# A change to a kernel

A Trainium2 kernel in Tile. Each change is traced through the code before it is run; then its result is given, and at the end why.

## The inputs

From the reference program:

~~~python
D_MODEL = 2048
BATCH = 1
SEQ = 512
DEPTH = 1
GRID_W = 64
MIX_DIM = D_MODEL
CONV_DIM = MIX_DIM // 2
NA_HEADS = 16
NA_HEAD_DIM = 64
NA_DIM = NA_HEADS * NA_HEAD_DIM
CONV_K = 31
WIN_H = 8
WIN_W = 16
IN_COLS = 2 * CONV_DIM + 3 * NA_DIM
D_FF = 5632
FFN_K = 3
EPS = 1e-6
kernel_name = "hybrid_conformer_conv_natten_convffn"
_drawn_inputs = setup_inputs
def setup_inputs(seed: int = 0) -> dict:
    key = jax.random.key(seed)
    ks = jax.random.split(key, 18)
    L = DEPTH
    def nrm(k, shape, scale):
        return jax.random.normal(k, shape, jnp.float32) * scale
    return {
        "x": nrm(ks[0], (BATCH, SEQ, D_MODEL), 1.0),
        "attn_norm_g": 1.0 + nrm(ks[1], (L, D_MODEL), 0.02),
        "w_in": nrm(ks[2], (L, D_MODEL, IN_COLS), D_MODEL ** -0.5),
        "conv_dw_w": nrm(ks[3], (L, CONV_K, CONV_DIM), CONV_K ** -0.5),
        "conv_dw_b": nrm(ks[4], (L, CONV_DIM), 0.02),
        "conv_ln_g": 1.0 + nrm(ks[5], (L, CONV_DIM), 0.02),
        "conv_ln_b": nrm(ks[6], (L, CONV_DIM), 0.02),
        "rpb": nrm(ks[7], (L, NA_HEADS, 2 * WIN_H - 1, 2 * WIN_W - 1), 0.1),
        "conv_out_g": 1.0 + nrm(ks[8], (L, CONV_DIM), 0.02),
        "na_out_g": 1.0 + nrm(ks[9], (L, NA_DIM), 0.02),
        "w_out": nrm(ks[10], (L, MIX_DIM, D_MODEL), MIX_DIM ** -0.5),
        "ffn_norm_g": 1.0 + nrm(ks[11], (L, D_MODEL), 0.02),
        "w_up": nrm(ks[12], (L, D_MODEL, 2 * D_FF), D_MODEL ** -0.5),
        "ffn_dw_w": nrm(ks[13], (L, FFN_K, 2 * D_FF), FFN_K ** -0.5),
        "ffn_dw_b": nrm(ks[14], (L, 2 * D_FF), 0.02),
        "w_down": nrm(ks[15], (L, D_FF, D_MODEL), D_FF ** -0.5),
        "final_norm_g": 1.0 + nrm(ks[16], (D_MODEL,), 0.02),
    }
def setup_inputs(seed=0):
    import zlib
    import numpy as np
    out = dict(_drawn_inputs(seed))
    spreads = {}
    factors = {'conv_dw_b': 2.711,
     'conv_ln_g': 4.234,
     'conv_ln_b': 4.912,
     'conv_out_g': 5.575,
     'na_out_g': 5.259,
     'ffn_norm_g': 5.03,
     'ffn_dw_b': 5.051,
     'final_norm_g': 2.902}
    for name, (base, spread) in spreads.items():
        noise = np.random.default_rng([zlib.crc32(name.encode()), seed]).standard_normal(out[name].shape)
        drawn = base * np.exp(spread * noise) if base else spread * noise
        out[name] = __import__('jax').numpy.asarray(drawn.astype(out[name].dtype))
    for name, factor in factors.items():
        out[name] = (out[name] * factor).astype(out[name].dtype)
    return out
~~~

## The kernel

This version passes the check below.

~~~python
from contextlib import ExitStack, contextmanager, nullcontext
import numpy as np
import concourse.bass as bass
import concourse.tile as tile
from concourse import mybir
from concourse.masks import make_identity
from concourse._compat import with_exitstack
F32 = mybir.dt.float32
F32R = mybir.dt.float32r
AF = mybir.ActivationFunctionType
ALU = mybir.AluOpType
AX = mybir.AxisListType
P = 128
D = 2048
S = 512
GW = 64
CONV = 1024
HEADS = 16
DH = 64
NA = 1024
CK = 31
WH = 8
WW = 16
FF = 5632
EPS = 1e-6
KD = D // P
NC_ = CONV // P
NP_ = HEADS // 2
NF = FF // P
U = 8
PAD = CK // 2
BLK = 16
NB = GW // BLK
HG = 8
KEYS = ((0, 0), (1, 0), (1, 1), (0, 2))
WITHIN = ((0, 1, 2, 3), (1, 0, 3, 2))
H = S // 2
NK = NF // 2
KEEP = 4
NT = 75
NR = 9
AHEAD = 3
FAR = 8
NW = 4
WARM = 11
SOONER = 100
TAPS = 4
NEG = -1.0e30
TURN = (3, 2, 4, 5, 1, 0, 6)
FIRST = (3, 2, 5, 0)
TURN2 = (3, 0, 4, 1, 2, 6, 5)
Q = D // 2 // S
TAIL = 4
ROW = 2048
ORDER = "aaaqqaqaaaqqaqqq"
NORM_AT = 5
LATER = (5, 6)
RA_AFTER = 5
PCOLS = [("g1", KD), ("dww", NC_ * CK), ("dwb", NC_), ("lng", NC_), ("lnb", NC_), ("cog", NC_),
         ("nag", NC_), ("g2", KD), ("fww", 2 * NF * 3), ("fwb", 2 * NF)]
POFF = {}
_o = 0
for _n, _w in PCOLS:
    POFF[_n] = _o
    _o += _w
NPAR = _o
@with_exitstack
def layer(ctx: ExitStack, tc: tile.TileContext, xT, xn, w_0, w_in, w_out, w_up, w_down, par, tab, g3, out):
    nc = tc.nc
    consts = ctx.enter_context(tc.tile_pool(name="consts", bufs=1))
    wpool = ctx.enter_context(tc.tile_pool(name="w", bufs=3))
    tp = ctx.enter_context(tc.tile_pool(name="t", bufs=NT))
    sm = ctx.enter_context(tc.tile_pool(name="sm", bufs=2))
    dram = ctx.enter_context(tc.tile_pool(name="dram", bufs=1, space=bass.MemoryType.DRAM))
    psm = ctx.enter_context(tc.tile_pool(name="psm", bufs=3, space=bass.MemoryType.PSUM))
    psa = ctx.enter_context(tc.tile_pool(name="psa", bufs=1, space=bass.MemoryType.PSUM))
    @contextmanager
    def shifted(by):
        at = tc.cur_priority
        tc.cur_priority = max(at + by, 0)
        yield
        tc.cur_priority = at + (tc.cur_priority - max(at + by, 0))
    def t2(name, dt=F32):
        return tp.tile([P, S], dt, tag="t2k", name=name)
    def t4(shape, name):
        return wpool.tile(shape, F32, tag="raw", name=name, bufs=NR)
    prm = consts.tile([P, NPAR], F32, name="prm")
    g1 = consts.tile([P, KD], F32, name="g1")
    nc.scalar.dma_start(g1, par[:, :KD])
    cuts = (0, 1, 2, 4, 8, 12, 16)
    first = []
    for k0, k1 in zip(cuts[:3], cuts[1:4]):
        first.append(t2("we")[:, :2 * (k1 - k0) * P])
        nc.scalar.dma_start(first[-1], w_0[:, 2 * k0 * P:2 * k1 * P])
    def pc(name, i):
        o = POFF[name] + i
        return prm[:, o:o + 1]
    ones_r = consts.tile([P, P], F32R, name="ones")
    ones = ones_r.bitcast(F32)
    nc.vector.memset(ones, 1.0)
    idle = t2("idle")
    nc.scalar.activation(idle[:, :1], ones[:, :1], AF.Sqrt)
    ps = psm.tile([P, S], F32, tag="mm", name="warm")
    for _ in range(WARM):
        nc.tensor.matmul(ps[:, :P], ones, ones, start=True, stop=True)
    ident = consts.tile([P, P], F32, name="ident")
    make_identity(nc, ident)
    def raw_unit(src, n):
        raw = t4([P, U * P], "raw")
        return raw, nc.sync.dma_start(raw[:, :n], src)
    def parts(raw, n):
        hi = wpool.tile([P, U * P], F32R, tag="whi", name="whi", bufs=NW)
        lo = wpool.tile([P, U * P], F32R, tag="wlo", name="wlo", bufs=NW)
        with tc.issue_after(copies.pop().ins) if copies else nullcontext():
            i = nc.scalar.activation(hi[:, :n], raw[:, :n], AF.Copy)
        j = nc.vector.tensor_sub(lo[:, :n], raw[:, :n], hi[:, :n].bitcast(F32))
        with tc.issue_after(j.ins), shifted(600):
            for _ in range(min(len(taps), TAPS)):
                taps.pop(0)()
        return hi, lo, i, j
    def unit(src, n):
        return parts(raw_unit(src, n)[0], n)[:2]
    tight, taps, copies = [], [], []
    def group(ps, ws, ms, first, last):
        for k, ((hi, _, wk), (mh, ml)) in enumerate(zip(ws, ms)):
            hi = hi[:, wk * P:(wk + 1) * P]
            nc.tensor.matmul(ps, hi, mh, start=first and k == 0, stop=False)
            nc.tensor.matmul(ps, hi, ml, start=False, stop=False)
        for k, ((_, lo, wk), (mh, _)) in enumerate(zip(ws, ms)):
            i = nc.tensor.matmul(ps, lo[:, wk * P:(wk + 1) * P], mh, start=False, stop=last and k == len(ws) - 1)
        return i
    steps, asteps = [], []
    def tick(behind):
        for todo in (steps, asteps):
            while todo:
                try:
                    with tc.issue_after(behind.ins):
                        next(todo[0])
                    break
                except StopIteration:
                    todo.pop(0)
    plan, made = [], []
    def weights():
        at = weights.at
        weights.at += 1
        for i in range(at, min(at + 1 + FAR, len(plan))):
            if i in sums:
                sums.pop(i)()
        while len(made) < min(at + 1 + AHEAD, len(plan)):
            made.append(plan[len(made)]())
        return made[at]
    weights.at = 0
    sums = {}
    A11, A12, A21, A22 = range(4)
    wsum = {c: [dram.tile([P, U * P], F32, name=f"ws{c}_{k}") for k in range(NK)] for c in (1, 2, 4, 6)}
    jobs = [(c, k) for c in (1, 4, 2, 6) for k in range(NK)]
    open_job = []
    def behind(i, ins):
        tc.add_manual_dep(i.ins, ins.ins.name,
                          mybir.DependencyInfo(mybir.DependencyClass.Sync, mybir.DependencyReason.DATA),
                          reason="behind")
    def sum_ahead(ins):
        job = jobs.pop(0) if jobs else None
        if job:
            c, k = job
            a = {1: w_down[k, A22], 2: w_down[k, A21], 4: wsum[1][k], 6: wsum[4][k]}[c]
            behind(nc.gpsimd.dma_start(wsum[c][k], a), ins)
        if open_job:
            c, k = open_job.pop()
            nc.gpsimd.dma_start(wsum[c][k], w_down[k, {1: A21, 2: A11, 4: A11, 6: A12}[c]], accum_op=ALU.add,
                                max_dma_last_dim=ROW)
        if job:
            open_job.append(job)
    def split(src, g, name):
        h, l = t2(name + "h", F32R), t2(name + "l", F32R)
        nc.scalar.activation(h, src, AF.Copy, scale=g)
        nc.vector.scalar_tensor_tensor(l, src, g, h.bitcast(F32), op0=ALU.mult, op1=ALU.subtract)
        return h, l
    def sum_sq(acc, src, first, to=slice(0, S)):
        if first:
            nc.scalar.activation(acc, src, AF.Square)
        else:
            q = t2("sq")[:, to]
            nc.scalar.activation(q, src, AF.Square)
            nc.vector.tensor_add(acc, acc, q)
    def stat():
        if where:
            return psa.tile([P, S], F32, tag="tr", name="st", bufs=2)
        return psa.tile([P, 2, S], F32, tag="sc", name="st")[:, 0]
    where = []
    def root_steps(sums, n, name, bank=None):
        v, r, y = (sm.tile([P, S // P], F32, tag="rs" + c, name="rs" + c) for c in "vry")
        h = sm.tile([P, S // P], F32R, tag="rsh", name="rsh")
        nc.vector.tensor_scalar(v, sums, 1.0 / n, EPS, op0=ALU.mult, op1=ALU.add)
        nc.scalar.activation(r, v, AF.Sqrt)
        nc.vector.tensor_mul(y, r, r)
        nc.vector.tensor_add(y, y, v)
        nc.vector.reciprocal(y, y)
        nc.vector.scalar_tensor_tensor(y, y, 2.0, r, op0=ALU.mult, op1=ALU.mult)
        nc.vector.tensor_copy(h, y)
        nc.vector.tensor_sub(v, y, h.bitcast(F32))
        dg = [t2("dg", F32R) for _ in range(2)]
        for d, x in zip(dg, (h.bitcast(F32), v)):
            for i in range(S // P):
                nc.vector.tensor_scalar(d[:, i * P:(i + 1) * P], ident, x[:, i:i + 1], None, op0=ALU.mult)
        yield
        ps = bank() if bank else stat()
        for i in range(2):
            nc.tensor.matmul(ps, ones_r, dg[i], start=i == 0, stop=i == 1)
        res = t2(name)
        nc.scalar.activation(res, ps, AF.Copy)
        return res
    def rsqrt_steps(acc, n, name, bank=None):
        ps = stat()
        for i in range(S // P):
            nc.tensor.matmul(ps[:, i:i + 1], acc[:, i * P:(i + 1) * P], ones[:, 0:1], start=True, stop=True)
        return (yield from root_steps(ps[:, :S // P], n, name, bank))
    xs, x1 = [], []
    pin = tc.keep_in_program_order
    def split_x(k, x):
        h, l = t2("xh", F32R), t2("xl", F32R)
        pin(nc.scalar.activation(h, x, AF.Copy, scale=g1[:, k:k + 1]))
        pin(nc.vector.scalar_tensor_tensor(l, x, g1[:, k:k + 1], h.bitcast(F32), op0=ALU.mult, op1=ALU.subtract))
        xs.append((h, l))
    def piece(raw, k0, k1):
        if k1 - k0 > 2:
            raw, i = raw_unit(w_0[:, 2 * k0 * P:2 * k1 * P], 2 * (k1 - k0) * P)
            pin(i)
            w = parts(raw, 2 * (k1 - k0) * P)
        else:
            w = t2("weh", F32R)[:, :2 * (k1 - k0) * P], t2("wel", F32R)[:, :2 * (k1 - k0) * P]
            w += nc.scalar.activation(w[0], raw, AF.Copy), nc.vector.tensor_sub(w[1], raw, w[0].bitcast(F32))
        pin(w[2])
        pin(w[3])
        return k0, k1, w[0], w[1]
    pieces, early = [], []
    for k in range(2):
        x = t2("x")
        pin(nc.sync.dma_start(x, xT[0][:, k * S:(k + 1) * S]))
        split_x(k, x)
        pieces.append(piece(first[k], k, k + 1))
    for p, at in ((1, 2), (2, 3), (3, 0), (4, 4), (5, 0), (6, 5), (7, 0)):
        x = t4([P, 2 * S], "x")
        pin(nc.sync.dma_start(x, xT[p]))
        for k in range(2):
            split_x(2 * p + k, x[:, k * S:(k + 1) * S])
        if at:
            pieces.append(piece(first[2] if at == 2 else None, cuts[at], cuts[at + 1]))
    squares = sm.tile([P, S // P, 2], F32, tag="ss", name="ss")
    for u in range(2):
        raw, i = raw_unit(w_in[NC_ + 1, :, u * U * P:(u + 1) * U * P], U * P)
        pin(i)
        for t in range(2 * u, 2 * u + 2):
            for i in range(2):
                x = t4([P, D // 2], "xn")
                pin(nc.sync.dma_start(x, xn[t * P:(t + 1) * P, i * D // 2:(i + 1) * D // 2]))
                if t == 2 * u and i == 0:
                    w = parts(raw, U * P)
                    pin(w[2])
                    pin(w[3])
                    early.append(w[:2])
                pin(nc.scalar.activation(x, x, AF.Square, accum_out=squares[:, t, i:i + 1]))
    last = pin(nc.sync.dma_start(prm, par))
    for i in range(6):
        plan.append(lambda i=i: early[i - 4] if i > 3 else None)
    a_, q_ = iter(range(NC_)), iter(range(NP_))
    for step in ORDER:
        i = next(a_ if step == "a" else q_)
        for n in ((NC_ + i, i) if step == "a" else (2 * NC_ + j * NP_ + i for j in range(3))):
            for u in range(KD // U):
                plan.append(lambda n=n, u=u: unit(w_in[n, :, u * U * P:(u + 1) * U * P], U * P))
    del plan[6:12]
    for half in range(2):
        for d in range(KD):
            plan.append(lambda half=half, d=d: unit(w_out[half, d], U * P))
    rstd, late = [], []
    def stats1():
        for _ in range(3):
            yield
        sums = sm.tile([P, S // P], F32, tag="s1", name="s1")
        nc.vector.tensor_reduce(sums, squares, axis=AX.X, op=ALU.add)
        rstd.append((yield from root_steps(sums, D, "rstd1")))
    steps.append(stats1())
    def project(n):
        ps = psm.tile([P, S], F32, tag="mm", name="pj")
        for u in range(KD // U):
            w = weights()
            m = group(ps, [(*w, k) for k in range(U)], xs[u * U:(u + 1) * U], u == 0, u == KD // U - 1)
            tick(m)
            if weights.at > 6 and weights.at % 2:
                sum_ahead(m)
            while late:
                late.pop()()
        return ps
    ys, ypair = [], []
    def glu(i):
        pg, pv = project(NC_ + i), project(i)
        late.append(lambda: gated(i, pg, pv))
    def first_glu():
        two = [psa.tile([P, S], F32, tag="tr", name="pj", bufs=2) for _ in range(2)]
        for n, (k0, k1, hi, lo) in enumerate(pieces):
            if n > 1:
                weights()
            for k in range(k0, k1):
                for x in range(2):
                    for i, ps in enumerate(two):
                        o = (2 * (k - k0) + i) * P
                        nc.tensor.matmul(ps, hi[:, o:o + P], xs[k][x], start=k == x == 0, stop=False)
            for k in range(k0, k1):
                for i, ps in enumerate(two):
                    o = (2 * (k - k0) + i) * P
                    m = nc.tensor.matmul(ps, lo[:, o:o + P], xs[k][0], start=False, stop=k == KD - 1)
            if n > 1:
                tick(m)
        late.append(lambda: gated(0, *two))
    def gated(i, pg, pv):
        g = t2("gate")
        nc.vector.tensor_mul(g, pg, rstd[0])
        nc.scalar.activation(g, g, AF.Sigmoid)
        nc.vector.tensor_mul(g, g, rstd[0])
        h = t2("ch")
        nc.vector.tensor_mul(h, pv, g)
        if i % 2 == 0:
            ypair.append(t4([P, 2, S], "y"))
        y = ypair[-1][:, i % 2]
        def tap(j):
            o = POFF["dww"] + i * CK + j
            a, b = max(PAD - j, 0), S + min(PAD - j, 0)
            if j == PAD:
                nc.vector.tensor_scalar(y, h, prm[:, o:o + 1], pc("dwb", i), op0=ALU.mult, op1=ALU.add)
            else:
                nc.vector.scalar_tensor_tensor(y[:, a:b], h[:, a + j - PAD:b + j - PAD], prm[:, o:o + 1], y[:, a:b],
                                               op0=ALU.mult, op1=ALU.add)
        taps.extend(lambda j=j: tap(j) for j in [PAD] + [j for j in range(CK) if j != PAD])
        ys.append(y)
    ma, ra = [], []
    def group_a():
        yield
        while taps:
            yield
        acc = t2("acc")
        nc.vector.tensor_add(acc, ys[0], ys[1])
        for i in range(2, NC_):
            nc.vector.tensor_add(acc, acc, ys[i])
        yield
        ps = psa.tile([P, 2, S], F32, tag="sc", name="st")[:, 0]
        nc.tensor.matmul(ps, ones, acc, start=True, stop=True)
        mu = t2("mu")
        nc.vector.tensor_scalar(mu, ps, 1.0 / CONV, None, op0=ALU.mult)
        acc = t2("acc")
        for i in range(NC_):
            nc.vector.tensor_sub(ys[i], ys[i], mu)
            sum_sq(acc, ys[i], i == 0)
        yield
        yield
        r = yield from rsqrt_steps(acc, CONV, "rln")
        acc = t2("acc")
        for i in range(NC_):
            nc.vector.tensor_mul(ys[i], ys[i], r)
            nc.scalar.activation(ys[i], ys[i], AF.Silu, scale=pc("lng", i), bias=pc("lnb", i))
            ma.append(split(ys[i], pc("cog", i), "ma"))
        for i in range(NC_):
            sum_sq(acc, ys[i], i == 0)
        for _ in range(RA_AFTER):
            yield
        ra.append((yield from rsqrt_steps(acc, CONV, "ra",
                                          lambda: psa.tile([P, S], F32, tag="po", name="st"))))
    mb, rb = [], []
    acc_na = t2("accna")
    def grid(t, c0, w):
        return t.rearrange("p (r c) -> p r c", c=GW)[:, :, c0:c0 + w]
    def qkv(p):
        got = []
        for j, nm in enumerate("qkv"):
            ps = project(2 * NC_ + j * NP_ + p)
            if nm == "q":
                t = t2(nm)
                by = "p (r b c) -> p r b c"
                nc.vector.tensor_mul(t.rearrange("p (b r c) -> p r b c", b=NB, r=WH),
                                     ps.rearrange(by, b=NB, r=WH), rstd[0].rearrange(by, b=NB, r=WH))
            else:
                t = t2(nm)
                by = "p (r g c) -> p r g c"
                nc.vector.tensor_mul(t.rearrange("p (g r c) -> p r g c", g=2 * NB, r=WH),
                                     ps.rearrange(by, g=2 * NB, r=WH), rstd[0].rearrange(by, g=2 * NB, r=WH))
            if nm == "k":
                ks = t2("ks")
                at = "p (n s k) -> p n s k"
                for i, by in enumerate((slice(1, NB), slice(0, NB - 1))):
                    nc.scalar.activation(ks.rearrange(at, s=2, k=DH)[:, :NB - 1, i], t.rearrange(at, s=2, k=DH)[:, by, i],
                                         AF.Copy)
                t = t, ks
            got.append(t)
        return got
    def attend(p, q, ks, v):
        hps = [slice(j * DH, (j + 1) * DH) for j in range(2)]
        vt, soft = [], []
        def turned_v():
            ps = psa.tile([P, NB, P], F32, tag="po", name="trv")
            for c in range(NB):
                m = nc.tensor.transpose(ps[:, c, :], v[:, c * P:(c + 1) * P], ident)
                if c:
                    pin(m)
            vt.extend(t2("vt").rearrange("p (c k) -> p c k", c=NB) for _ in range(2))
            nc.scalar.activation(vt[0], ps, AF.Copy)
            for hp, by in zip(hps, (slice(1, NB), slice(0, NB - 1))):
                nc.scalar.activation(vt[1][hp, :NB - 1], ps[hp, by], AF.Copy)
        def scores(b0, both, more=False):
            for i in range(2):
                b = b0 + i
                for j, hp in enumerate(hps):
                    m = nc.tensor.matmul(both[j][:, i, :], q[hp, b * P:(b + 1) * P],
                                         ks[KEYS[b][0]][hp, KEYS[b][1] * P:][:, :2 * P],
                                         start=True, stop=True)
                    if more or i or j:
                        pin(m)
        def softmax(both):
            two = tabs.pop(0)
            for j in range(2):
                tb = two[:, j]
                s = t2("s").rearrange("p (i k) -> p i k", i=2)
                nc.vector.scalar_tensor_tensor(s, both[j], DH ** -0.5, tb, op0=ALU.mult, op1=ALU.add)
                nm = sm.tile([P, 2], F32, tag="nm", name="nm")
                nc.vector.tensor_reduce(nm, s, axis=AX.X, op=ALU.max, negate=True)
                su = sm.tile([P, 2], F32, tag="su", name="su")
                for i in range(2):
                    nc.scalar.activation(s[:, i], s[:, i], AF.Exp, bias=nm[:, i:i + 1], accum_out=su[:, i:i + 1])
                nc.vector.reciprocal(su, su)
                for i in range(2):
                    nc.scalar.activation(s[:, i], s[:, i], AF.Copy, scale=su[:, i:i + 1])
                soft.append(s)
        pts = []
        def turn(two, more=False):
            for j in range(2):
                s, ps = soft.pop(0), two[j]
                for i in range(2):
                    for ch in range(2):
                        m = nc.tensor.transpose(ps[:, 2 * i + ch, :], s[:, i, ch * P:(ch + 1) * P], ident)
                        if more or i or j or ch:
                            pin(m)
        def turned_p(two):
            for ps in two:
                pt = t2("pt").rearrange("p (c k) -> p c k", c=4)
                with shifted(-SOONER):
                    i = nc.scalar.activation(pt, ps, AF.Copy)
                pts.append(pt)
            copies[:] = [i]
        def values(po, b0, more=False):
            for i in range(2):
                b = b0 + i
                for ch in range(2):
                    for j in (1, 0):
                        hp = hps[j]
                        m = nc.tensor.matmul(grid(po, b * BLK, BLK)[hp], vt[KEYS[b][0]][:, KEYS[b][1] + ch, hp],
                                             pts[b0 + j][:, 2 * i + ch, :], start=(ch == 0), stop=(ch == 1))
                        if more or (i, ch, j) != (0, 0, 1):
                            pin(m)
        tabs = []
        def table(b0):
            tb = t4([P, 2, 2, 2 * P], "tab")
            i = nc.sync.dma_start(tb, tab[2 * p:2 * p + 2, :, b0 // 2:b0 // 2 + 2].rearrange("h p k c -> p h k c"))
            if p == 0:
                pin(i)
            tabs.append(tb)
        table(0)
        table(2)
        yield
        both = psa.tile([P, 2, 2, 2 * P], F32, tag="sc", name="sc")
        both = [both[:, j] for j in range(2)]
        more = [psa.tile([P, 2, 2 * P], F32, tag="tr", name="sc", bufs=2) for _ in range(2)]
        turned_v()
        scores(0, both, True)
        scores(2, more, True)
        softmax(both)
        softmax(more)
        for _ in range(4 if p in LATER else 3):
            yield
        both = psa.tile([P, 2, 4, P], F32, tag="sc", name="trp")
        both = [both[:, j] for j in range(2)]
        more = [psa.tile([P, 4, P], F32, tag="tr", name="trp", bufs=2) for _ in range(2)]
        turn(both)
        turn(more, True)
        turned_p(both + more)
        yield
        po = psa.tile([P, S], F32, tag="po", name="po")
        values(po, 0)
        values(po, 2, True)
        ao = t2("ao")
        nc.scalar.activation(ao, po, AF.Copy)
        mb.append(split(ao, pc("nag", p), "mb"))
        sum_sq(acc_na, ao, p == 0)
        yield
    p, n = -1, 0
    for step in ORDER:
        if step == "a":
            if n < 2:
                with tc.issue_after(last.ins):
                    glu(n) if n else first_glu()
            else:
                glu(n)
            n += 1
            continue
        p += 1
        steps.append(attend(p, *qkv(p)))
        if p == NORM_AT:
            asteps.append(group_a())
    x2 = []
    for d in range(KD):
        xk = t2("x2")
        nc.sync.dma_start(xk, xT[d // 2][:, d % 2 * S:(d % 2 + 1) * S])
        x2.append(xk)
    def out_half(m, read):
        for d in range(KD):
            w = weights()
            ps = psm.tile([P, S], F32, tag="mm", name="po2")
            i = group(ps, [(*w, k) for k in range(U)], m, True, True)
            tick(i)
            if d % 3 == 0:
                sum_ahead(i)
            read(d, ps)
    wait = []
    def norm_b():
        rb.append((yield from rsqrt_steps(acc_na, NA, "rna")))
    def read_a(d, ps):
        wait.append((d, ps))
        while ra and wait:
            d, ps = wait.pop(0)
            t = t2("oa")
            nc.vector.tensor_mul(t, ps, ra[0])
            nc.vector.tensor_add(x2[d], x2[d], t)
    steps.append(norm_b())
    assert len(ma) == NC_
    out_half(ma, read_a)
    assert not steps and not asteps and not wait
    acc2 = t2("acc2")
    xt = dram.tile([S // P, P, D], F32, name="xt")
    comb = [[] for _ in range(7)]
    def halves(src, c):
        t = t2("xc", F32R)
        nc.scalar.activation(t[:, :H], src, AF.Copy)
        nc.vector.tensor_sub(t[:, H:], src, t[:, :H].bitcast(F32))
        comb[c].append(t)
    def turned(d):
        ps = psa.tile([P, S // P, P], F32, tag="tr", name="trx", bufs=2)
        for t in range(S // P):
            nc.tensor.transpose(ps[:, t, :], x2[d][:, t * P:(t + 1) * P], ident)
        r = t2("xt").rearrange("p (t k) -> p t k", t=S // P)
        nc.scalar.activation(r, ps, AF.Copy, scale=1.0 if d < KD // 2 else -1.0)
        nc.scalar.dma_start(xt[:, :, d * P:(d + 1) * P].rearrange("t p k -> p t k"), r)
    def after(d, ps):
        t = t2("oa")
        nc.vector.tensor_mul(t, ps, rb[0])
        nc.vector.tensor_add(x2[d], x2[d], t)
        t = t2("b")
        nc.scalar.activation(t, x2[d], AF.Copy, scale=pc("g2", d))
        bs[d % 2] = t[:, :H], t[:, H:]
        if d % 2 == 0:
            return
        (b11, b12), (b21, b22) = bs
        t, u = t2("t"), t2("t")
        t1, t2_, t3, t4_ = t[:, :H], t[:, H:], u[:, :H], u[:, H:]
        halves(b11, 3)
        nc.vector.tensor_sub(t3, b22, b12)
        halves(t3, 2)
        nc.vector.tensor_sub(t1, b11, b12)
        nc.vector.scalar_tensor_tensor(t2_, b22, -1.0, t1, op0=ALU.mult, op1=ALU.subtract)
        halves(t2_, 4)
        halves(b21, 5)
        halves(t1, 1)
        nc.vector.scalar_tensor_tensor(t4_, t2_, -1.0, b21, op0=ALU.mult, op1=ALU.subtract)
        halves(t4_, 0)
        halves(b22, 6)
        for i in (d - 1, d):
            sum_sq(acc2, x2[i], i == 0)
        for i in (d - 2, d - 1):
            if i >= 0:
                turned(i)
    bs = [None, None]
    rstd2 = []
    fwn = consts.tile([P, 3 * NF], F32, name="fwn")
    nc.vector.tensor_scalar(fwn, prm[:, POFF["fww"] + 3 * NF:POFF["fww"] + 6 * NF], -1.0, None, op0=ALU.mult)
    def stats2():
        rstd2.append((yield from rsqrt_steps(acc2, D, "rstd2")))
        turned(KD - 1)
    def factors(f, at):
        def load(q):
            a["q", q] = raw_unit(w_up[f, q], U * P)[0]
            return a["q", q]
        def summed(c, q1, q2):
            a[c] = raw_unit(w_up[f, q1], U * P)[0]
            nc.gpsimd.dma_start(a[c], w_up[f, q2], accum_op=ALU.add)
        def make(c):
            if c in plain and ("q", plain[c]) not in a:
                load(plain[c])
            if c in plain:
                return a["q", plain[c]]
            if c == 1:
                return a[1]
            if c == 4:
                add(a[2], a[2], load(A22))
            elif c == 6:
                add(a[2], a[2], a["q", A12])
            return a[2]
        a = {}
        plain = {0: A22, 3: A11, 5: A12}
        sums[at + TURN.index(2)] = lambda: summed(2, A21, A11)
        sums[at + TURN.index(1)] = lambda: summed(1, A22, A21)
        return [lambda c=c: parts(make(c), U * P)[:2] for c in TURN]
    add = nc.vector.tensor_add
    for f in range(NF):
        plan.extend(factors(f, len(plan)))
    order2 = [*range(NK - KEEP // 2, NK), *range(NK - KEEP // 2)]
    def unit2(c, k):
        return unit(wsum[c][k] if c in wsum else w_down[k, {0: A22, 3: A11, 5: A12}[c]], U * P)
    for c in TURN2:
        for k in order2:
            plan.append(lambda c=c, k=k: (unit2(c, k), pre.pop(0) if pre else operand(c, k)))
    out_half(mb, after)
    where.append(1)
    steps.append(stats2())
    pa = psa.tile([P, 2, S], F32, tag="sc", name="pu")[:, 0]
    pe = psa.tile([P, S], F32, tag="po", name="pu")
    pd_, pb, pc_ = (psm.tile([P, S], F32, tag="mm", name="pu") for _ in range(3))
    for x in (pe, pd_, pb):
        nc.tensor.matmul(x, comb[3][0][:, :P], comb[3][0], start=True, stop=True)
    def up(f, done):
        def product(c, ps, more):
            hi, lo = wt = weights()
            turns = [(part, n, k) for part, n in ((lo, H), (hi, S))[::-1 if c in FIRST else 1]
                     for k in range(U)]
            if f == 0 and c == 3:
                turns.sort(key=lambda a: a[2])
            for j, (part, n, k) in enumerate(turns):
                i = nc.tensor.matmul(ps[:, :n], part[:, k * P:(k + 1) * P], comb[c][k][:, :n],
                                     start=j == 0 and not more, stop=j == 2 * U - 1, skip_group_check=more)
                if j == 0 and tight:
                    pin(i)
            tick(i)
            done(TURN.index(c), i)
        def copied(to, ps):
            with shifted(-100):
                nc.scalar.activation(to, ps, AF.Copy)
        def folded(to, ps):
            nc.scalar.activation(to, ps[..., H:], AF.Copy)
            add(to, to, ps[..., :H])
        product(3, pa, False)
        tight[:] = [1] * (f > 0)
        copied(pd_, pa)
        product(2, pc_, False)
        w = t2("w")[:, :H]
        folded(w, pc_)
        product(4, pa, True)
        copied(pe, pa)
        product(5, pd_, True)
        g = t2("g")
        folded(g[:, :H], pd_)
        product(1, pa, True)
        copied(pb, pa)
        product(0, pe, True)
        v = t2("vl")
        by = v.rearrange("p (i t) -> p i t", i=2)
        folded(by[:, 1], pa)
        folded(by[:, 0], pe)
        add(by, by, w.unsqueeze(1).broadcast_to([P, 2, H]))
        product(6, pb, True)
        folded(g[:, H:], pb)
        return g, v
    def conv3(a, n):
        y = t2("uy")
        o = POFF["fww"] + 3 * n
        w, o = (prm, o) if n < NF else (fwn, o - POFF["fww"] - 3 * NF)
        nc.scalar.activation(y, a, AF.Identity, scale=w[:, o + 1:o + 2], bias=pc("fwb", n))
        nc.vector.scalar_tensor_tensor(y[:, 1:], a[:, :S - 1], w[:, o:o + 1], y[:, 1:], op0=ALU.mult, op1=ALU.add)
        nc.vector.scalar_tensor_tensor(y[:, :S - 1], a[:, 1:], w[:, o + 2:o + 3], y[:, :S - 1],
                                       op0=ALU.mult, op1=ALU.add)
        return y
    hs = [None] * NF
    hd = [dram.tile([P, S], F32, name=f"h{f}") for f in range(NF - KEEP)]
    def hidden(f, done):
        g, v = up(f, done)
        def finish():
            nc.vector.tensor_mul(g, g, rstd2[0])
            a = conv3(g, f)
            yield
            nc.vector.tensor_mul(v, v, rstd2[0])
            b = conv3(v, NF + f)
            yield
            nc.scalar.activation(a, a, AF.Silu)
            nc.vector.tensor_mul(a, a, b)
            if f < NF - KEEP:
                nc.sync.dma_start(hd[f], a)
            else:
                hs[f] = a
        if f == NF - 1:
            steps.append(finish())
        else:
            for _ in finish():
                pass
    def operand(c, k):
        if c in (3, 5, 6):
            src = hs[2 * k + (c != 3)][:, H if c == 6 else 0:][:, :H]
        else:
            (b11, b12), (b21, b22) = ((hs[i][:, :H], hs[i][:, H:]) for i in (2 * k, 2 * k + 1))
            t = t2("hc")
            src, m = t[:, :H], t[:, H:]
            if c == 2:
                nc.vector.tensor_sub(src, b22, b12)
            elif c == 1:
                nc.vector.tensor_sub(src, b11, b12)
            else:
                nc.vector.tensor_sub(m, b11, b12)
                nc.vector.scalar_tensor_tensor(src, b22, -1.0, m, op0=ALU.mult, op1=ALU.subtract)
                if c == 0:
                    nc.vector.scalar_tensor_tensor(src, src, -1.0, b21, op0=ALU.mult, op1=ALU.subtract)
        t = t2("ho", F32R)
        nc.scalar.activation(t[:, :H], src, AF.Copy)
        nc.vector.tensor_sub(t[:, H:], src, t[:, :H].bitcast(F32))
        return t
    back = [f for p in range(2) for f in range(p, NF - KEEP, 2)]
    pre = []
    def again(at, i):
        if at in (1, 3):
            pre.extend(operand(TURN2[0], k) for k in order2[len(pre):KEEP // 2 + (at > 1)])
        for _ in range(6):
            if back:
                f = back.pop(0)
                hs[f] = t2("h")
                behind(nc.gpsimd.dma_start(hs[f], hd[f]), i)
    def paced(at, i):
        if at == 3:
            sum_ahead(i)
    for f in range(NF):
        hidden(f, again if f == NF - 1 else paced)
    assert not jobs and not open_job and not back
    tight.clear()
    def four(first):
        if first:
            b = psa.tile([P, 2, S], F32, tag="sc", name="pd2")
            return [b[:, 0], b[:, 1]] + [psa.tile([P, S], F32, tag="tr", name="pd", bufs=2) for _ in range(2)]
        return [psm.tile([P, S], F32, tag="mm", name="pd") for _ in range(3)] + [psa.tile([P, S], F32, tag="po",
                                                                                         name="pd")]
    def product2(c, ps, more):
        def feed(got, banks, start, stop):
            for kind in range(3):
                for i in banks:
                    t, d = divmod(i, Q)
                    d = slice(d * S, (d + 1) * S)
                    for j, ((wh, wl), h) in enumerate(got):
                        o = H if kind == 1 else 0
                        w = wl if kind == 2 else wh
                        m = nc.tensor.matmul(ps[i], h[:, o + t * P:o + (t + 1) * P], w[:, d],
                                             start=start and not more and kind == 0 and j == 0,
                                             stop=stop and kind == 2 and j == len(got) - 1, skip_group_check=more)
            return m
        n = NK - TAIL if c == TURN2[-1] else NK
        for j in range(n):
            tick(feed([weights()], range(2 * Q), j == 0, j == NK - 1))
        if n < NK:
            got = [weights() for _ in range(NK - n)]
            assert not steps
            for i in range(2 * Q):
                feed(got, [i], False, True)
                yield i
    def rest(th, dh):
        r = []
        for i in range(2 * Q):
            t, d = divmod(i, Q)
            x = t2("xr")
            o = (Q * dh + d) * S
            nc.sync.dma_start(x, xt[2 * th + t][:, o:o + S])
            r.append(x)
        return r
    gs = []
    def factors3():
        for d in range(2 * Q):
            gs.append(t2("g3"))
            nc.sync.dma_start(gs[d], g3[:, d * S:(d + 1) * S])
            yield
        for g in gs[Q:]:
            nc.vector.tensor_scalar(g, g, -1.0, None, op0=ALU.mult)
            yield
    sq = [sm.tile([P, 2, 2 * Q], F32, tag="sq", name="sq") for _ in range(2)]
    def taken(x, ps):
        for a, b in zip(x, ps):
            add(a, a, b)
            yield
    def ready(x, ps, th, dh, only=range(2 * Q), fused=()):
        for i in only:
            t, d = divmod(i, Q)
            o = d + Q * (1 - dh)
            d += Q * dh
            add(x[i], x[i], ps[i])
            q = t2("sq")
            nc.scalar.activation(q, x[i], AF.Square, accum_out=sq[th][:, t, o:o + 1])
            if i not in fused:
                nc.vector.tensor_mul(x[i], x[i], gs[d])
            yield
    def all_but_one(th, t):
        m = sm.tile([P, 1], F32, tag="nm", name="rsm")
        nc.vector.tensor_reduce(m, sq[th][:, t, :2 * Q - 1], axis=AX.X, op=ALU.add)
        nc.vector.tensor_scalar(m, m, 1.0 / D, EPS, op0=ALU.mult, op1=ALU.add)
        return m
    def write(th, t, ys, most=None, fused=()):
        most = most or all_but_one(th, t)
        v, r, y = (sm.tile([P, 1], F32, tag="rs" + c, name="rs" + c) for c in "vry")
        last = sq[th][:, t, 2 * Q - 1:]
        nc.scalar.activation(r, last, AF.Sqrt, scale=1.0 / D, bias=most)
        nc.vector.tensor_scalar(v, last, 1.0 / D, most, op0=ALU.mult, op1=ALU.add)
        nc.vector.scalar_tensor_tensor(v, r, r, v, op0=ALU.mult, op1=ALU.add)
        nc.vector.reciprocal(v, v)
        nc.vector.tensor_scalar(y, v, r, 2.0, op0=ALU.mult, op1=ALU.mult)
        for d in reversed(range(Q)):
            for dh in range(2):
                i = t * Q + d
                x = ys[dh][i]
                if dh:
                    nc.scalar.activation(x, x, AF.Copy, scale=y)
                elif i in fused:
                    nc.vector.scalar_tensor_tensor(x, x, y, gs[d], op0=ALU.mult, op1=ALU.mult)
                else:
                    nc.vector.tensor_scalar(x, x, y, None, op0=ALU.mult)
                o = (Q * dh + d) * S
                (nc.scalar if dh else nc.sync).dma_start(out[(2 * th + t) * P:(2 * th + t + 1) * P, o:o + S], x)
                yield
    def run(c, ps, more):
        for _ in product2(c, ps, more):
            pass
    def then(*g):
        for x in g:
            yield from x
    a = four(True)
    run(3, a, False)
    e3 = rest(0, 0)
    steps.append(taken(e3, a))
    b = four(False)
    run(0, b, False)
    e0 = rest(0, 1)
    steps += [taken(e0, b), factors3()]
    run(4, a, True)
    e4 = rest(1, 0)
    steps.append(taken(e4, a))
    b = four(False)
    run(1, b, False)
    e1 = rest(1, 1)
    steps.append(taken(e1, b))
    run(2, a, True)
    steps += [ready(e0, a, 0, 1), ready(e1, a, 1, 1)]
    run(6, b, True)
    steps += [ready(e4, b, 1, 0), write(1, 0, (e4, e1)), write(1, 1, (e4, e1))]
    a = four(True)
    fused = [i for i in range(2 * Q) if i % Q == Q - 1]
    for i in product2(5, a, False):
        with shifted(-100):
            for _ in ready(e3, a, 0, 0, (i,), fused):
                pass
            if i % Q == Q - 2:
                most = all_but_one(0, i // Q)
        if i % Q == Q - 1:
            for _ in write(0, i // Q, (e3, e0), most, fused):
                pass
def _cols(a):
    return np.asarray(a).reshape(-1, P).T
def _units(w):
    k, n = w.shape
    return w.reshape(k // P, P, n // P, P).transpose(2, 1, 0, 3).reshape(n // P, P, k)
def kernel(**inputs):
    import concourse.bacc as bacc
    from concourse.bass_utils import run_bass_kernel_spmd
    a = {n: np.asarray(v) for n, v in inputs.items()}
    xT = np.ascontiguousarray(a["x"][0].T.reshape(KD // 2, 2, P, S).transpose(0, 2, 1, 3)).reshape(KD // 2, P, 2 * S)
    w_in = np.ascontiguousarray(_units(a["w_in"][0]))
    w_0 = np.ascontiguousarray(np.stack([w_in[NC_].reshape(P, KD, P), w_in[0].reshape(P, KD, P)], 2)).reshape(P, -1)
    wo = a["w_out"][0]
    w_out = np.stack([_units(wo[:CONV]), _units(wo[CONV:])])
    w_up = _units(a["w_up"][0])
    w_down = np.ascontiguousarray(a["w_down"][0].reshape(NK, 2, P, 2, U * P).transpose(0, 3, 1, 2, 4)
                                  .reshape(NK, 4, P, U * P))
    wu = w_up.reshape(2, NF, P, KD // 2, 2, P).transpose(1, 0, 4, 2, 3, 5).reshape(NF, 4, P, U * P)
    w_up = np.ascontiguousarray(wu)
    par = np.concatenate([
        _cols(a["attn_norm_g"][0]),
        a["conv_dw_w"][0].T.reshape(NC_, P, CK).transpose(1, 0, 2).reshape(P, -1),
        _cols(a["conv_dw_b"][0]), _cols(a["conv_ln_g"][0]), _cols(a["conv_ln_b"][0]),
        _cols(a["conv_out_g"][0]), _cols(a["na_out_g"][0]), _cols(a["ffn_norm_g"][0]),
        a["ffn_dw_w"][0].T.reshape(2 * NF, P, 3).transpose(1, 0, 2).reshape(P, -1),
        _cols(a["ffn_dw_b"][0])], axis=1)
    g3 = np.ascontiguousarray(np.broadcast_to(a["final_norm_g"], (P, D)))
    rpb = a["rpb"][0]
    qr, qc = np.divmod(np.arange(P), BLK)
    kg, kr, kc = np.unravel_index(np.arange(2 * P), (NB, WH, HG))
    tab = np.full((HEADS, 3, P, 2 * P), NEG, rpb.dtype)
    for kind, b in ((0, 0), (1, 1), (2, 3)):
        c = b * BLK + qc[:, None]
        swapped, at = KEYS[b]
        k = ((2 * at + swapped + np.array(WITHIN[swapped])[kg]) * HG + kc)[None, :]
        start = np.clip(c - WW // 2, 0, GW - WW)
        q_, k_ = np.nonzero((k >= start) & (k < start + WW))
        tab[:, kind, q_, k_] = rpb[:, kr[k_] - qr[q_] + WH - 1, (k - c)[q_, k_] + WW - 1]
    tab = np.ascontiguousarray(tab.transpose(0, 2, 1, 3))
    arrays = {"xT": xT, "xn": np.ascontiguousarray(a["x"][0]), "w_0": w_0, "w_in": w_in,
              "w_out": w_out, "w_up": w_up, "w_down": w_down,
              "par": np.ascontiguousarray(par), "tab": tab, "g3": g3}
    nc = bacc.Bacc("TRN2", target_bir_lowering=False, num_devices=1, dynamic_dma_scratch_size=1024)
    args = [nc.dram_tensor(f"in_{n}", v.shape, mybir.dt.from_np(v.dtype), kind="ExternalInput").ap()
            for n, v in arrays.items()]
    out = nc.dram_tensor("out_T", (S, D), F32, kind="ExternalOutput").ap()
    with tile.TileContext(nc) as tc:
        layer(tc, *args, out)
    r = run_bass_kernel_spmd(nc, [{f"in_{n}": v for n, v in arrays.items()}], core_ids=[0])
    return np.asarray(r.results[0]["out_T"])[None]
~~~

## The check

Each version is built for the chip and then run in the instruction-level simulator with its race detector on. The run must end, and the outputs must be finite and agree with the reference within bounds. A version can fail by a data race, a semaphore race, a deadlock, NaN or inf, wrong values, a read of memory that it has not written, or a refusal by the build. The simulator fills memory that was never written with NaN and refuses most reads of bytes that still belong to an earlier tile. Tile gives a tile its slot at its first write; tiles of one tag take their slots in the order in which the code first writes them, while other ready work may be reordered; a deadlock over slots is found when the kernel is built. The race detector takes semaphore waits and drains, with what follows from them, as order. Queue order serves between TensorE's matmuls and transposes, except in the row-tile case below; on another engine it does not order a compute instruction's write after an earlier compute instruction's read, whatever the distance. It also counts as data races, when nothing orders them, two engines on one PSUM bank and 32-partition quadrant, reads included; two matmuls from different row tiles of one tiling mode into one bank and quadrant; and two Pool instructions in which different Q7 cores both read or both write the same 16 partitions, the cores being counted from each operand's start partition. A wait on an engine's compute instruction covers its earlier compute instructions. Most reads of SBUF or PSUM bytes last written under another tensor's name are refused, padding included.

## Change 1, to the kernel above

~~~diff
--- before.py
+++ after.py
@@ -32,8 +32,11 @@
 BLK = 16
 NB = GW // BLK
 HG = 8
-KEYS = ((0, 0), (1, 0), (1, 1), (0, 2))
-WITHIN = ((0, 1, 2, 3), (1, 0, 3, 2))
+EDGE, MID = (0, 3), (1, 2)
+KEYS = ((0, 0, 3 * DH), (1, 0, 4 * DH), (1, 2 * DH, 4 * DH), (0, 5 * DH, 3 * DH))
+ALL, LOW, HIGH = slice(0, P), slice(0, DH), slice(DH, P)
+ATEDGE = ((0, 0, P, ALL, 0), (0, P, P + DH, LOW, 1), (1, 0, DH, LOW, 3), (1, DH, P + DH, ALL, 2))
+ATMID = tuple((i, c * P, (c + 1) * P, ALL, 2 * i + c) for i in range(2) for c in range(2))
 H = S // 2
 NK = NF // 2
 KEEP = 4
@@ -405,21 +408,18 @@
             nc.scalar.activation(vt[0], ps, AF.Copy)
             for hp, by in zip(hps, (slice(1, NB), slice(0, NB - 1))):
                 nc.scalar.activation(vt[1][hp, :NB - 1], ps[hp, by], AF.Copy)
-        def scores(b0, both, more=False):
-            for i in range(2):
-                b = b0 + i
+        def scores(pair, both, more=False):
+            for i, b in enumerate(pair):
+                swapped, at, w = KEYS[b]
                 for j, hp in enumerate(hps):
-                    m = nc.tensor.matmul(both[j][:, i, :], q[hp, b * P:(b + 1) * P],
-                                         ks[KEYS[b][0]][hp, KEYS[b][1] * P:][:, :2 * P],
+                    m = nc.tensor.matmul(both[j][:, i, :], q[hp, b * P:(b + 1) * P], ks[swapped][hp, at:at + w],
                                          start=True, stop=True)
                     if more or i or j:
                         pin(m)
-        def softmax(both):
-            two = tabs.pop(0)
+        def softmax(both, w, tb):
             for j in range(2):
-                tb = two[:, j]
-                s = t2("s").rearrange("p (i k) -> p i k", i=2)
-                nc.vector.scalar_tensor_tensor(s, both[j], DH ** -0.5, tb, op0=ALU.mult, op1=ALU.add)
+                s = t2("s")[:, :2 * w].rearrange("p (i k) -> p i k", i=2)
+                nc.vector.scalar_tensor_tensor(s, both[j], DH ** -0.5, tb(j), op0=ALU.mult, op1=ALU.add)
                 nm = sm.tile([P, 2], F32, tag="nm", name="nm")
                 nc.vector.tensor_reduce(nm, s, axis=AX.X, op=ALU.max, negate=True)
                 su = sm.tile([P, 2], F32, tag="su", name="su")
@@ -430,61 +430,58 @@
                     nc.scalar.activation(s[:, i], s[:, i], AF.Copy, scale=su[:, i:i + 1])
                 soft.append(s)
         pts = []
-        def turn(two, more=False):
+        def turn(two, places, more=False):
             for j in range(2):
                 s, ps = soft.pop(0), two[j]
-                for i in range(2):
-                    for ch in range(2):
-                        m = nc.tensor.transpose(ps[:, 2 * i + ch, :], s[:, i, ch * P:(ch + 1) * P], ident)
-                        if more or i or j or ch:
-                            pin(m)
+                for n, (i, k0, k1, rows, c) in enumerate(places):
+                    m = nc.tensor.transpose(ps[rows, c, :], s[:, i, k0:k1], ident)
+                    if more or n or j:
+                        pin(m)
         def turned_p(two):
             for ps in two:
-                pt = t2("pt").rearrange("p (c k) -> p c k", c=4)
+                pt = t2("pt")[:, :ps.shape[1] * P].rearrange("p (c k) -> p c k", k=P)
                 with shifted(-SOONER):
                     i = nc.scalar.activation(pt, ps, AF.Copy)
                 pts.append(pt)
             copies[:] = [i]
-        def values(po, b0, more=False):
-            for i in range(2):
-                b = b0 + i
-                for ch in range(2):
+        def values(po, pair, pt, places, more=False):
+            for i, b in enumerate(pair):
+                mine = [x for x in places if x[0] == i]
+                for n, (_, k0, k1, rows, c) in enumerate(mine):
+                    swapped, at, _ = KEYS[b]
                     for j in (1, 0):
                         hp = hps[j]
-                        m = nc.tensor.matmul(grid(po, b * BLK, BLK)[hp], vt[KEYS[b][0]][:, KEYS[b][1] + ch, hp],
-                                             pts[b0 + j][:, 2 * i + ch, :], start=(ch == 0), stop=(ch == 1))
-                        if more or (i, ch, j) != (0, 0, 1):
+                        m = nc.tensor.matmul(grid(po, b * BLK, BLK)[hp], vt[swapped][rows, (at + k0) // P, hp],
+                                             pt[j][rows, c, :], start=n == 0, stop=n == len(mine) - 1)
+                        if more or (i, n, j) != (0, 0, 1):
                             pin(m)
-        tabs = []
-        def table(b0):
-            tb = t4([P, 2, 2, 2 * P], "tab")
-            i = nc.sync.dma_start(tb, tab[2 * p:2 * p + 2, :, b0 // 2:b0 // 2 + 2].rearrange("h p k c -> p h k c"))
+        we, wm = KEYS[0][2], KEYS[1][2]
+        te, tm = t4([P, 2, 2 * we], "tab"), t4([P, 2, wm], "tab")
+        for tb, at in ((te, slice(0, 2 * we)), (tm, slice(2 * we, None))):
+            i = nc.sync.dma_start(tb, tab[2 * p:2 * p + 2, :, at].rearrange("h p k -> p h k"))
             if p == 0:
                 pin(i)
-            tabs.append(tb)
-        table(0)
-        table(2)
         yield
-        both = psa.tile([P, 2, 2, 2 * P], F32, tag="sc", name="sc")
-        both = [both[:, j] for j in range(2)]
-        more = [psa.tile([P, 2, 2 * P], F32, tag="tr", name="sc", bufs=2) for _ in range(2)]
+        both = psa.tile([P, 2, S], F32, tag="sc", name="sc")
+        both = [both[:, j, :2 * we].rearrange("p (i k) -> p i k", i=2) for j in range(2)]
+        more = [psa.tile([P, 2, wm], F32, tag="tr", name="sc", bufs=2) for _ in range(2)]
         turned_v()
-        scores(0, both, True)
-        scores(2, more, True)
-        softmax(both)
-        softmax(more)
+        scores(EDGE, both, True)
+        scores(MID, more, True)
+        softmax(both, we, lambda j: te[:, j].rearrange("p (i k) -> p i k", i=2))
+        softmax(more, wm, lambda j: tm[:, j].unsqueeze(1).broadcast_to([P, 2, wm]))
         for _ in range(4 if p in LATER else 3):
             yield
         both = psa.tile([P, 2, 4, P], F32, tag="sc", name="trp")
-        both = [both[:, j] for j in range(2)]
+        both = [both[:, j, :4] for j in range(2)]
         more = [psa.tile([P, 4, P], F32, tag="tr", name="trp", bufs=2) for _ in range(2)]
-        turn(both)
-        turn(more, True)
+        turn(both, ATEDGE)
+        turn(more, ATMID, True)
         turned_p(both + more)
         yield
         po = psa.tile([P, S], F32, tag="po", name="po")
-        values(po, 0)
-        values(po, 2, True)
+        values(po, EDGE, pts[:2], ATEDGE)
+        values(po, MID, pts[2:], ATMID, True)
         ao = t2("ao")
         nc.scalar.activation(ao, po, AF.Copy)
         mb.append(split(ao, pc("nag", p), "mb"))
@@ -887,16 +884,19 @@
     g3 = np.ascontiguousarray(np.broadcast_to(a["final_norm_g"], (P, D)))
     rpb = a["rpb"][0]
     qr, qc = np.divmod(np.arange(P), BLK)
-    kg, kr, kc = np.unravel_index(np.arange(2 * P), (NB, WH, HG))
-    tab = np.full((HEADS, 3, P, 2 * P), NEG, rpb.dtype)
-    for kind, b in ((0, 0), (1, 1), (2, 3)):
+    tab = np.full((HEADS, P, 2 * KEYS[0][2] + KEYS[1][2]), NEG, rpb.dtype)
+    o = 0
+    for b in (0, 3, 1):
         c = b * BLK + qc[:, None]
-        swapped, at = KEYS[b]
-        k = ((2 * at + swapped + np.array(WITHIN[swapped])[kg]) * HG + kc)[None, :]
+        swapped, at, w = KEYS[b]
+        g = np.arange(at, at + w) // DH
+        g = g + 1 + np.where(g % 2, -1, 1) if swapped else g
+        kr, kc = np.divmod(np.arange(w) % DH, HG)
+        k = (g * HG + kc)[None, :]
         start = np.clip(c - WW // 2, 0, GW - WW)
         q_, k_ = np.nonzero((k >= start) & (k < start + WW))
-        tab[:, kind, q_, k_] = rpb[:, kr[k_] - qr[q_] + WH - 1, (k - c)[q_, k_] + WW - 1]
-    tab = np.ascontiguousarray(tab.transpose(0, 2, 1, 3))
+        tab[:, q_, o + k_] = rpb[:, kr[k_] - qr[q_] + WH - 1, (k - c)[q_, k_] + WW - 1]
+        o += w
     arrays = {"xT": xT, "xn": np.ascontiguousarray(a["x"][0]), "w_0": w_0, "w_in": w_in,
               "w_out": w_out, "w_up": w_up, "w_down": w_down,
               "par": np.ascontiguousarray(par), "tab": tab, "g3": g3}
~~~

### Trace

1. Hunks in order.
 - Constants: `KEYS` gains a width; `WITHIN` goes; `EDGE`, `MID`, `ALL`, `LOW`, `HIGH`, `ATEDGE`, `ATMID` are new.
 - `scores` takes a block pair and slices `ks` by `at` and `w`. `softmax` takes a width and a table function.
 - `turn` and `values` walk `places`. `turned_p` copies `ps.shape[1]` chunks.
 - The tables become `te` [128, 2, 384] and `tm` [128, 2, 256] in tag "raw". The score tile of tag "sc" becomes [128, 2, 512], sliced to 384 columns. The "trp" tile stays [128, 2, 4, 128], sliced `:4`.
 - Host: `tab` becomes [16, 128, 640].

2. Do the key ranges cover the windows? Block 0 has columns 0..15, so its windows span columns 0..22, that is groups 0..2, and `(0, 0, 3 * DH)` gives 192 keys. Block 3 has starts 40..48, groups 5..7, keys 320..511, and `(0, 5 * DH, 3 * DH)` matches. Block 1 needs groups 1..4 and block 2 groups 3..6. The copy `ks.rearrange(...)[:, :NB - 1, i]` orders `ks[1]` as 2, 1, 4, 3, 6, 5. From 0, 256 keys are groups 2, 1, 4, 3; from 128 they are 4, 3, 6, 5. Both cover their windows.

3. Does the host table follow that order? For b = 1, g = 0, 1, 2, 3 and `g + 1 + np.where(g % 2, -1, 1)` gives 2, 1, 4, 3. For b = 0 and 3, g is 0..2 and 5..7. The offsets `o` are 0, 192, 384 and the total is 640. Block 2 reuses block 1's table: neither block is clipped, and both its columns and its keys shift by 16, so the differences agree. The table is right.

4. Table tiles: `te` holds 2 × 384 × 4 = 3072 bytes and `tm` 2048, against 4096 for a raw tile. `tab[2 * p:2 * p + 2, :, at]` gives [2, 128, 384] and then [2, 128, 256], which match. Each is written whole by its DMA before `softmax`. The count in tag "raw" stays two per `attend`, so slot order does not change.

5. Scores: `both[:, j, :2 * we]` is 384 columns, 1536 bytes, inside bank j. Head j = 0 reads partitions 0..63 and j = 1 reads 64..127, so these are two row tiles. Their outputs go to `both[0]` and `both[1]`, which are different banks; `more` likewise has one bank per j. The PSUM page's prohibition on different row tiles in one bank is therefore not met here. Each matmul is its own start/stop group on disjoint columns, so clearing the bits costs nothing.

6. Softmax: `s` is [128, 2, 192] or [128, 2, 256] over the written part of its tile. `scalar_tensor_tensor` takes one PSUM input and one SBUF input, within the Trainium skill's limit of one PSUM tensor input (PSUM page). For the middle pair, `tm[:, j].unsqueeze(1).broadcast_to([P, 2, wm])` is a zero-step read, legal for a source. Only bytes of `s` that were written are used.

7. `turn(both, ATEDGE)`, run by hand for j = 0. `both[:, j, :4]` is one bank, as four chunks of 128 columns.
 - n = 0: (0, 0, 128, ALL, 0) writes partitions 0..127, chunk 0.
 - n = 1: (0, 128, 192, LOW, 1) transposes 64 keys into partitions 0..63, chunk 1.
 - n = 2: (1, 0, 64, LOW, 3) writes partitions 0..63, chunk 3.
 - n = 3: (1, 64, 192, ALL, 2) writes all of chunk 2.
 Partitions 64..127 of chunks 1 and 3 receive nothing. The name `HIGH` is defined but appears in no place tuple. j = 1 leaves the same hole in the other bank.

8. Does anything read the hole? `turned_p(both + more)` runs `nc.scalar.activation(pt, ps, AF.Copy)` with `ps` = `both[j]`, all 128 partitions, and `ps.shape[1]` = 4. So it reads [128, 4, 128], including partitions 64..127 of columns 128..255 and 384..511. Is there another writer under this "trp" tile? Between `both = psa.tile([P, 2, 4, P], F32, tag="sc", name="trp")` and the copy there are only the two `turn` calls, and the second writes `more`.

9. What do those bytes hold? Tag "sc" has one slot. At p = 0 the score tile wrote columns 0..383 of both banks on every partition, so partitions 64..127 of columns 128..255 were last written as the score tile. Columns 384..511 were not touched by the scores; they hold an older tile's data or fill. A transpose with 64 output partitions writes quadrants 0 and 1 only, so even its bits do not reach partitions 64..127. The read is of an earlier tile's bytes, which the check refuses. It depends on no schedule: the copy waits for the transposes, and nothing else ever fills the hole. It occurs in the first `attend`.

10. `values`, remaining. For b = 0, n = 0 uses `vt[0][:, 0, hp]` and n = 1 uses `vt[0][0:64, 1, hp]`, keys 128..191, which is right. For b = 3, n = 0: `(at + k0) // P` = 320 // 128 = 2 and rows LOW give `vt[0][0:64, 2]`, keys 256..319, group 4. The probabilities there belong to group 5, keys 320..383, at rows 64..127 of that chunk. So the product pairs weights with the wrong values: finite but wrong, and it comes later than step 8. n = 1: 384 // 128 = 3, all rows, right.

11. Row tiles in `po`: the 64-row matmuls all start at row 0 and the rest use all 128 rows. So no two distinct row tiles of one mode write the bank. Groups finish before the next start in the same quadrants: i = 0 completes n = 0 and 1 for both j before i = 1 starts. The middle pair has chunks (0 + k0) / 128 = 0, 1 and (128 + k0) / 128 = 1, 2, and `vt[1]` is filled for chunks 0..2. `pts` has four entries when sliced `[:2]` and `[2:]`. All sound.

12. Weighing. Two faults stand. The copy of a "trp" bank whose upper halves of chunks 1 and 3 have no writer is certain, and it is met in the first attention pair. The wrong rows of V for block 3 would give wrong values, but only at outputs computed after that copy. NaN is less likely to be named first, since the refused read comes at the copy itself and `values` takes only rows LOW of those chunks. The forecast is a refused read of another tile's or unwritten PSUM bytes.

Verdict before the run: it reads memory that it has not written, or goes out of bounds (chance of passing: 3 in 100).

### Result

The version read memory that it had not written, or went out of bounds.

~~~text
RuntimeError: Attempt to read data for psum tensor trp_1245 (id: 19) accessed memory that's potentially conflicting with
  - st_503 (line 192, id: 5)
  - sc_1071 (line 465, id: 13)
~~~

## Trying a fix

Steps 8 and 9 found it: `trp_1245` is the edge tile, `sc_1071` the score tile in columns 128..255, `st_503` likely the older statistics tile in columns 384..511. Filling chunk 1 with `HIGH` and copying three chunks cures it; step 10's misplaced V rows go too.

~~~diff
--- before.py
+++ after.py
@@ -36,5 +36,5 @@
 KEYS = ((0, 0, 3 * DH), (1, 0, 4 * DH), (1, 2 * DH, 4 * DH), (0, 5 * DH, 3 * DH))
 ALL, LOW, HIGH = slice(0, P), slice(0, DH), slice(DH, P)
-ATEDGE = ((0, 0, P, ALL, 0), (0, P, P + DH, LOW, 1), (1, 0, DH, LOW, 3), (1, DH, P + DH, ALL, 2))
+ATEDGE = ((0, 0, P, ALL, 0), (0, P, P + DH, LOW, 1), (1, 0, DH, HIGH, 1), (1, DH, P + DH, ALL, 2))
 ATMID = tuple((i, c * P, (c + 1) * P, ALL, 2 * i + c) for i in range(2) for c in range(2))
 H = S // 2
@@ -407,4 +407,6 @@
             vt.extend(t2("vt").rearrange("p (c k) -> p c k", c=NB) for _ in range(2))
             nc.scalar.activation(vt[0], ps, AF.Copy)
+            for rows, c in ((HIGH, 1), (LOW, 2)):
+                nc.vector.memset(vt[0][rows, c], 0.0)
             for hp, by in zip(hps, (slice(1, NB), slice(0, NB - 1))):
                 nc.scalar.activation(vt[1][hp, :NB - 1], ps[hp, by], AF.Copy)
@@ -452,6 +454,6 @@
                     for j in (1, 0):
                         hp = hps[j]
-                        m = nc.tensor.matmul(grid(po, b * BLK, BLK)[hp], vt[swapped][rows, (at + k0) // P, hp],
-                                             pt[j][rows, c, :], start=n == 0, stop=n == len(mine) - 1)
+                        m = nc.tensor.matmul(grid(po, b * BLK, BLK)[hp], vt[swapped][:, (at + k0) // P, hp],
+                                             pt[j][:, c, :], start=n == 0, stop=n == len(mine) - 1)
                         if more or (i, n, j) != (0, 0, 1):
                             pin(m)
@@ -474,5 +476,5 @@
             yield
         both = psa.tile([P, 2, 4, P], F32, tag="sc", name="trp")
-        both = [both[:, j, :4] for j in range(2)]
+        both = [both[:, j, :3] for j in range(2)]
         more = [psa.tile([P, 4, P], F32, tag="tr", name="trp", bufs=2) for _ in range(2)]
         turn(both, ATEDGE)
~~~

Each edge bank now has three filled chunks and only those are copied. `HIGH` alone would put 64-row matmuls from two row tiles into `po`, a race; so V products use 128 rows, with group 3 in chunk 1 and group 4 in chunk 2 of `vt[0]` zeroed. Only the edge blocks read `vt[0]`, and neither needs those groups. The remaining risk is a transpose into partitions 64..127; no slot is added, so a pass is likely. Chance of passing: 88 in 100.

The patched version was refused by the build.

~~~text
DOES NOT COMPILE: (Matmult: I-1252)Source Kernel "kernel:"File "kernel.py",line 439 [INTERNAL_ERROR] [NCC_IBIR151] PSUM partition on transpose matrix multiplication outputs must be 0, got partition 64 instead!
[cut]
~~~

### A second try, on top of the first

The first try's layout was not refuted, but its patch fell short: it wrote the `HIGH` half by a transpose into `ps[64:128, 1, :]`, and NCC_IBIR151 says a transpose must write from partition 0, not 64. The printed trace is cut. Line 439 is likely the transpose in `turn`; ATEDGE's third place alone starts at 64. No such transpose is needed. An edge `s` holds 2 x 192 adjacent columns: 0..191 are block 0's keys 0..191, and 192..383 are block 3's keys 320..511. Columns 128..255 are therefore keys 128..191, then 320..383: one full transpose writes `LOW` and `HIGH` of chunk 1 together from partition 0. The same flat walk gives a middle tile's four chunks. `turn` must thus get `s` flat and step through it by 128.

~~~diff
--- before.py
+++ after.py
@@ -421,5 +421,6 @@
         def softmax(both, w, tb):
             for j in range(2):
-                s = t2("s")[:, :2 * w].rearrange("p (i k) -> p i k", i=2)
+                flat = t2("s")[:, :2 * w]
+                s = flat.rearrange("p (i k) -> p i k", i=2)
                 nc.vector.scalar_tensor_tensor(s, both[j], DH ** -0.5, tb(j), op0=ALU.mult, op1=ALU.add)
                 nm = sm.tile([P, 2], F32, tag="nm", name="nm")
@@ -431,12 +432,12 @@
                 for i in range(2):
                     nc.scalar.activation(s[:, i], s[:, i], AF.Copy, scale=su[:, i:i + 1])
-                soft.append(s)
+                soft.append(flat)
         pts = []
-        def turn(two, places, more=False):
+        def turn(two, more=False):
             for j in range(2):
                 s, ps = soft.pop(0), two[j]
-                for n, (i, k0, k1, rows, c) in enumerate(places):
-                    m = nc.tensor.transpose(ps[rows, c, :], s[:, i, k0:k1], ident)
-                    if more or n or j:
+                for c in range(ps.shape[1]):
+                    m = nc.tensor.transpose(ps[:, c, :], s[:, c * P:(c + 1) * P], ident)
+                    if more or c or j:
                         pin(m)
         def turned_p(two):
@@ -478,6 +479,6 @@
         both = [both[:, j, :3] for j in range(2)]
         more = [psa.tile([P, 4, P], F32, tag="tr", name="trp", bufs=2) for _ in range(2)]
-        turn(both, ATEDGE)
-        turn(more, ATMID, True)
+        turn(both)
+        turn(more, True)
         turned_p(both + more)
         yield
~~~

Every transpose is now 128 by 128 from partition 0, as in the passing kernel: three per edge bank, four per middle bank. The copies read only filled chunks. `values` still finds block 0 in chunks 0 and 1 and block 3 in chunks 1 and 2; the zeroed V rows cancel the other block's half. No slot or pool changes. What remains is a build rule on the zeroing writes or a hidden later fault, neither likely. Chance of passing: 91 in 100.

The patched version passed the check.

The check confirms the three-chunk copy, the shared transpose and the full-height V products together; no hunk was tested alone, and the patched version was not run on a chip. The fault is cured: every copied chunk has a writer. The narrow scores and tables stay. Given up are the 64-row V products, and two `memset` calls are added per `attend`. Left to tidy: the `rows` fields in `ATEDGE` and `ATMID`, which nothing uses now.

## Why change 1 failed

The deciding rule is the check's: most reads of bytes still belonging to an earlier tile are refused, this copy's among them, whatever is later done with the copied values. The kernel before the change turned 128 keys into all 128 partitions of every chunk, so nothing was left over.



On a chip this copy would be harmless (not run): `values` reads only rows `LOW` of chunks 1 and 3. The separate V fault in the same version would give wrong numbers there.

The trace in hindsight. Steps 7 to 9 decided it, and they hold. Recounted: 192 + 192 + 256 = 640 table columns, 3072 and 2048 bytes in a 4096-byte slot, key orders 2, 1, 4, 3, 6, 5. Step 10's second fault holds on recount too: 320 // 128 = 2 with rows 0..63 gives keys 256..319, group 4, under probabilities of group 5. No run shows it alone; the patched version lacks it, since the zeroed `vt[0][LOW, 2]` leaves only keys 320..383 of that chunk in the product.

To carry over. When a transpose into a PSUM tile is narrowed to part of its partitions, check that every later read of the tile takes only bytes written under it, that the transpose's output still starts at partition 0, and that each half chunk of weights meets the V rows of the same keys, or rows of zeros where it belongs to another block.
